# A change to a kernel

A Trainium2 kernel in raw Bass for eight cores. Each change is traced through the code before it is run; then its result is given, and at the end why.

## The inputs

From the reference program:

~~~python
D_MODEL = 2048
BATCH = 1
SEQ = 256
DEPTH = 1
CHUNK = 64
WINDOW = 128
WIN_CHUNKS = WINDOW // CHUNK
BAND = WIN_CHUNKS * CHUNK
ATT_HEAD_DIM = 64
ATT_HEADS = D_MODEL // ATT_HEAD_DIM
ATT_GQA_RATIO = 8
ATT_KV_HEADS = ATT_HEADS // ATT_GQA_RATIO
ATT_GROUP = ATT_HEADS // ATT_KV_HEADS
ATT_WIDTH = ATT_HEADS * ATT_HEAD_DIM
ATT_KV_WIDTH = ATT_KV_HEADS * ATT_HEAD_DIM
RET_HEADS = 8
RET_V_DIM = D_MODEL // RET_HEADS
RET_QK_DIM = RET_V_DIM // 2
RET_QK_WIDTH = RET_HEADS * RET_QK_DIM
RET_V_WIDTH = RET_HEADS * RET_V_DIM
IN_SPLITS = (ATT_WIDTH, ATT_KV_WIDTH, ATT_KV_WIDTH, ATT_WIDTH,
             RET_QK_WIDTH, RET_QK_WIDTH, RET_V_WIDTH, RET_V_WIDTH,
             D_MODEL, D_MODEL)
IN_COLS = sum(IN_SPLITS)
EPS = 1e-6
NEG_INF = -1e30
kernel_name = "hybrid_swa_sink_retention_gated_block"
_drawn_inputs = setup_inputs
def setup_inputs(seed: int = 0) -> dict:
    key = jax.random.key(seed)
    ks = jax.random.split(key, 10)
    f32 = jnp.float32
    x = jax.random.normal(ks[0], (BATCH, SEQ, D_MODEL), f32)
    norm_w = 1.0 + 0.02 * jax.random.normal(ks[1], (DEPTH, D_MODEL), f32)
    w_in = jax.random.normal(ks[2], (DEPTH, D_MODEL, IN_COLS), f32) * D_MODEL ** -0.5
    q_norm_w = 1.0 + 0.02 * jax.random.normal(ks[3], (DEPTH, ATT_HEAD_DIM), f32)
    k_norm_w = 1.0 + 0.02 * jax.random.normal(ks[4], (DEPTH, ATT_HEAD_DIM), f32)
    sinks = 0.5 * jax.random.normal(ks[5], (DEPTH, ATT_HEADS), f32)
    ret_gn_w = 1.0 + 0.02 * jax.random.normal(ks[6], (DEPTH, RET_V_WIDTH), f32)
    w_br_attn = jax.random.normal(ks[7], (DEPTH, ATT_WIDTH, D_MODEL), f32) * ATT_WIDTH ** -0.5
    w_br_ret = jax.random.normal(ks[8], (DEPTH, RET_V_WIDTH, D_MODEL), f32) * RET_V_WIDTH ** -0.5
    w_out = jax.random.normal(ks[9], (DEPTH, D_MODEL, D_MODEL), f32) * D_MODEL ** -0.5
    return {"x": x, "norm_w": norm_w, "w_in": w_in, "q_norm_w": q_norm_w, "k_norm_w": k_norm_w,
            "sinks": sinks, "ret_gn_w": ret_gn_w, "w_br_attn": w_br_attn, "w_br_ret": w_br_ret,
            "w_out": w_out}
def setup_inputs(seed=0):
    import zlib
    import numpy as np
    out = dict(_drawn_inputs(seed))
    spreads = {}
    factors = {'norm_w': 4.142, 'q_norm_w': 8.0, 'k_norm_w': 8.0, 'sinks': 8.0, 'ret_gn_w': 8.0}
    for name, (base, spread) in spreads.items():
        noise = np.random.default_rng([zlib.crc32(name.encode()), seed]).standard_normal(out[name].shape)
        drawn = base * np.exp(spread * noise) if base else spread * noise
        out[name] = __import__('jax').numpy.asarray(drawn.astype(out[name].dtype))
    for name, factor in factors.items():
        out[name] = (out[name] * factor).astype(out[name].dtype)
    return out
~~~

## The kernel

This version passes the check below. Parts that the changes do not touch are left out, as marked.

~~~python
from contextlib import ExitStack
import concourse.bass as bass
from concourse import mybir
P = 128
SEQ = 256
D = 2048
CHUNK = 64
HD = 64
HEADS = D // HD
KV_HEADS = 4
KVW = KV_HEADS * HD
RET_HEADS = 8
RET_QK = 128
RET_V = D // RET_HEADS
EPS = 1e-6
CORES = 8
TILES = SEQ // P
OWN = slice(P - CHUNK, P)
KT = D // P
NB = 512
HALF = D // 2
LH = HEADS // 2
BANK_HEADS = NB // P
RET_PAIRS = RET_HEADS // 2
RET_COLS = RET_HEADS * CHUNK
COL_AQ, COL_KV = 0, D
COL_AZ = COL_KV + 2 * KVW
COL_RQ = COL_AZ + D
COL_RK = COL_RQ + RET_HEADS * RET_QK
COL_RV = COL_RK + RET_HEADS * RET_QK
COL_RZ = COL_RV + D
COL_GA = COL_RZ + D
COL_GR = COL_GA + D
STEPS = 8
WIDE_KT, DEEP_KT = 2, 4
DEEP_UNITS = KT // DEEP_KT
W_Q, W_RQ, W_AZ, W_GA, W_GR, W_RZ = (0, 1), 2, (3, 4), (5, 6), (7, 8), (9, 10)
W_BRA, W_RV, W_BRR, W_OUT, W_END = (11, 12), (13, 14), (15, 16), 17, 18
D_KV, D_RK, D_END = 0, 1, 3
WIDE_PER_DEEP = 8
OUT_PARTS, OUT_KT, OUT_NB = 2, 4, NB // 2
OUT_STEPS = STEPS // OUT_PARTS
_FIRST_WIDE = STEPS + STEPS // 2
UNITS = [("deep", n) for n in range(DEEP_UNITS)] + [("wide", n) for n in range(_FIRST_WIDE)]
for _g in range((D_END - D_RK) * DEEP_UNITS):
    UNITS.append(("deep", DEEP_UNITS + _g))
    UNITS += [("wide", _FIRST_WIDE + WIDE_PER_DEEP * _g + _w) for _w in range(WIDE_PER_DEEP)]
UNITS += [("wide", n) for n in range(sum(kind == "wide" for kind, _ in UNITS), W_END * STEPS)]
OUT_UNITS = STEPS
RING = 8
IN_FLIGHT = 3
W_SLOTS = 2
UNIT_ELEMS = DEEP_KT * NB
T_IDENT, T_DIST, T_SLOPE, T_ZETA = 0, P, 2 * P, 2 * P + LH
T_XI = T_ZETA + TILES * RET_HEADS
T_COLS = T_XI + RET_PAIRS
V_NORM, V_GN, V_Q, V_K, V_SINK = 0, KT, 2 * KT, 2 * KT + 1, 2 * KT + 2
V_COLS = V_SINK + LH
ALU = mybir.AluOpType
ACT = mybir.ActivationFunctionType
AX_X = mybir.AxisListType.X
F32 = mybir.dt.float32
F32R = mybir.dt.float32r
def after_wide(pair):
    return UNITS.index(("wide", STEPS * (pair + 1) - 1))
def after_deep(block):
    return UNITS.index(("deep", DEEP_UNITS * (block + 1) - 1))
def head_place(bank, i):
    return BANK_HEADS * (bank // 2) + i, bank % 2, bank // 2
class StepCount:
    def __init__(self, engine, sem):
        self.engine, self.sem, self.n = engine, sem, 0
    def __call__(self, instruction):
        instruction.then_inc(self.sem, 1)
        self.n += 1
        self.engine.wait_ge(self.sem, self.n)
def hybrid_block_kernel(nc, x, x_own, stream, w_out, vectors, tables, decay, out):
    KV_AT = after_deep(D_KV)
    RSTD_AT = 1
    K_SCALED_AT, K_T_AT = KV_AT + 1, KV_AT + 3
    OLD_AT = [KV_AT + 4 + g for g in range(4)]
    OLD_RSTD_AT = OLD_AT[-1] + 1
    Q_AT = [after_wide(W_Q[p]) for p in range(2)]
    Q_T_AT = Q_AT[1] + 2
    SCORES_AT = [Q_T_AT + 1 + b for b in range(4)]
    P_T_AT = [s + 3 for s in SCORES_AT]
    SINK_AT = SCORES_AT[-1] + 1
    PV_AT = P_T_AT[-1] + 2
    RQ_AT = after_wide(W_RQ)
    RQ_T_AT = RQ_AT + 2
    RK_AT = [after_deep(D_RK + b) for b in range(2)]
    RK_T_AT = [max(RK_AT[0], RQ_T_AT) + 2, RK_AT[1] + 2]
    AZ_AT = [after_wide(W_AZ[p]) for p in range(2)]
    A_T_AT = AZ_AT[1] + 2
    RET_SCORES_AT = max(A_T_AT, RK_T_AT[1]) + 1
    RZ_AT = [after_wide(W_RZ[p]) for p in range(2)]
    GA_AT = [after_wide(W_GA[p]) for p in range(2)]
    GR_AT = [after_wide(W_GR[p]) for p in range(2)]
    X_SPLIT_AT = RK_AT[1] + 1
    A_SPLIT_AT = RET_SCORES_AT + 1
    U_FIRST, U_LAST = A_SPLIT_AT + 2, UNITS.index(("wide", W_RV[0] * STEPS)) - 3
    U_AT = [U_FIRST + (U_LAST - U_FIRST) * c // (KT - 1) for c in range(KT)]
    RV_AT = [after_wide(W_RV[p]) for p in range(2)]
    GR_T_AT = [RV_AT[0] + 4, RV_AT[1] + 2]
    BRA_AT = [after_wide(W_BRA[p]) for p in range(2)]
    BRR_AT = [after_wide(W_BRR[p]) for p in range(2)]
    M_T_AT = [b + 2 for b in BRR_AT]
    OUT_AT = [len(UNITS) - OUT_UNITS + OUT_STEPS * (part + 1) - 1 for part in range(OUT_PARTS)]
    LAST = len(UNITS) - 1
    assert GR_T_AT[0] < UNITS.index(("wide", W_BRR[0] * STEPS)) <= GR_T_AT[1] < UNITS.index(("wide", W_BRR[0] * STEPS + 4))
    assert A_T_AT < UNITS.index(("wide", W_BRA[0] * STEPS))
    SPLIT_AT = {u - 2 if n >= DEEP_UNITS else u - 1: n for u, (kind, n) in enumerate(UNITS) if kind == "deep"}
    with ExitStack() as ctx:
        at = [(nc.sbuf_base + 31) // 32 * 32]
        def region(kb):
            start = at[0]
            at[0] += int(kb * 1024)
            return start
        def sb(name, shape, offset, dt=F32):
            size = 4
            for n in shape[1:]:
                size *= n
            return nc.alloc_sbuf_tensor_at(name, shape, dt, offset=offset), offset + (size + 31) // 32 * 32
# ... lines 124 to 127 left out
        w_raw, _ = sb("w_raw", [P, RING, UNIT_ELEMS], r_ring)
        w_hi, o = sb("w_hi", [P, W_SLOTS, WIDE_KT, NB], r_split, F32R)
        w_lo, o = sb("w_lo", [P, W_SLOTS, WIDE_KT, NB], o, F32R)
        hT_own, _ = sb("hT_own", [P, KT, P], r_hf)
# ... lines 132 to 140 left out
        out_s, o = sb("out_s", [P, NB], o)
        x_s, _ = sb("x_s", [P, TILES, D], r_x)
        uT, _ = sb("uT", [P, KT, RET_COLS], r_x)
        squares, _ = sb("squares", [P, D], r_rkT)
        rkT, _ = sb("rkT", [P, RET_HEADS, SEQ], r_rkT)
        aT_hi, o = sb("aT_hi", [P, TILES, RET_COLS], r_rkT, F32R)
        aT_lo, o = sb("aT_lo", [P, TILES, RET_COLS], o, F32R)
        rk_s, _ = sb("rk_s", [P, TILES, NB], r_rk)
        q_s, _ = sb("q_s", [P, 2, NB], r_q)
        gated_a, _ = sb("gated_a", [P, 2, NB], r_q)
        qT, _ = sb("qT", [P, STEPS, P], r_qT)
        rq_s, _ = sb("rq_s", [P, NB], r_qT)
        gaT, _ = sb("gaT", [P, STEPS, P], r_qT)
        hT_old, _ = sb("hT_old", [P, KT, P], r_scores)
        scores, _ = sb("scores", [P, LH, P], r_scores)
        q_sq, o = sb("q_sq", [P, NB], r_pT)
        kdup, o = sb("kdup", [P, KV_HEADS, 2, HD], o)
        pT, _ = sb("pT", [P, LH, P], r_pT)
        az, o = sb("az", [P, 2, NB], r_gates)
        rz, o = sb("rz", [P, 2, NB], o)
        sig_a, o = sb("sig_a", [P, 2, NB], o)
        sig_r, o = sb("sig_r", [P, 2, NB], o)
        kv_s, o = sb("kv_s", [P, NB], r_rest)
        kT, o = sb("kT", [P, KV_HEADS, P], o)
        rqT, o = sb("rqT", [P, RET_PAIRS, P], o)
        aT, o = sb("aT", [P, TILES, RET_COLS], o)
        decay_s, o = sb("decay_s", [P, RET_COLS], o)
        res, o = sb("res", [P, NB], o)
        tab, o = sb("tab", [P, T_COLS], o)
        vec, o = sb("vec", [P, V_COLS], o)
        ssq, o = sb("ssq", [P, TILES], o)
        rstd_x, o = sb("rstd_x", [P, TILES], o)
        rstd_own, o = sb("rstd_own", [P, 1], o)
        xi_own, o = sb("xi_own", [P, RET_PAIRS], o)
        zeta_x, o = sb("zeta_x", [P, TILES, RET_HEADS], o)
        neg_sink, o = sb("neg_sink", [P, LH], o)
        k_ss, o = sb("k_ss", [P, KV_HEADS], o)
# ... lines 178 to 190 left out
        assert o <= nc.sbuf_usable_end, (o, nc.sbuf_usable_end)
        ident = tab[:, T_IDENT:T_IDENT + P]
        dist = tab[:, T_DIST:T_DIST + P]
        q_col, k_col = vec[:, V_Q:V_Q + 1], vec[:, V_K:V_K + 1]
        sinks = vec[:, V_SINK:V_SINK + LH]
        wide_acc = [ctx.enter_context(nc.psum_tensor(f"wide_acc{p}", [P, NB], F32)) for p in range(2)]
        deep_acc = [ctx.enter_context(nc.psum_tensor(f"deep_acc{t}", [P, NB], F32)) for t in range(TILES)]
        mis = [ctx.enter_context(nc.psum_tensor(f"mis{m}", [P, NB], F32)) for m in range(4)]
        def sem(name):
            return ctx.enter_context(nc.semaphore(name))
        raw_loaded = [sem(f"raw_loaded{s}") for s in range(RING)]
        wide_done, wide_free = sem("wide_done"), [sem("wide_free0"), sem("wide_free1")]
        deep_hi, deep_lo, deep_done, deep_free = sem("deep_hi"), sem("deep_lo"), sem("deep_done"), sem("deep_free")
        x_loaded = [sem(f"x_loaded{n}") for n in range(3)]
        last_loaded, decay_loaded = [sem(f"last_loaded{k}") for k in range(OUT_KT)], sem("decay_loaded")
        tab_loaded, vec_loaded, res_loaded = sem("tab_loaded"), sem("vec_loaded"), sem("res_loaded")
        out_ready, out_stored = sem("out_ready"), sem("out_stored")
        xT_done, h_ready, hT_hi_ready, hT_ready = sem("xT_done"), sem("h_ready"), sem("hT_hi_ready"), sem("hT_ready")
        ssq_ready, var_ready, root_ready = sem("ssq_ready"), sem("var_ready"), sem("root_ready")
        rstd_ready, own_loaded, cols_ready = sem("rstd_ready"), sem("own_loaded"), sem("cols_ready")
        dve_step = sem("dve_step")
        k_staged, kT_done, kT_ready = sem("k_staged"), sem("kT_done"), sem("kT_ready")
        q_staged, qT_done, qT_ready = sem("q_staged"), sem("qT_done"), sem("qT_ready")
        scores_done, max_ready, probs_ready = sem("scores_done"), sem("max_ready"), sem("probs_ready")
        pT_done, pT_ready, pv_done = sem("pT_done"), sem("pT_ready"), sem("pv_done")
        sink_sum, sink_exp = sem("sink_sum"), sem("sink_exp")
        az_sig, gated_a_ready, gaT_done, gaT_ready = sem("az_sig"), sem("gated_a_ready"), sem("gaT_done"), sem("gaT_ready")
        rq_staged, rqT_done, rqT_ready = sem("rq_staged"), sem("rqT_done"), sem("rqT_ready")
        rk_staged, rkT_done, rkT_ready = sem("rk_staged"), sem("rkT_done"), sem("rkT_ready")
        ret_scored, aT_ready, aT_hi_ready, aT_lo_ready = sem("ret_scored"), sem("aT_ready"), sem("aT_hi_ready"), sem("aT_lo_ready")
        x_hi_ready, x_lo_ready, u_done = sem("x_hi_ready"), sem("x_lo_ready"), sem("u_done")
        uT_ready = [sem("uT_even_ready"), sem("uT_odd_ready")]
        rz_sig, gated_r_ready, grT_done, grT_ready = sem("rz_sig"), sem("gated_r_ready"), sem("grT_done"), sem("grT_ready")
        sig_a_ready, sig_r_ready = sem("sig_a_ready"), sem("sig_r_ready")
        merged_ready, mT_done, mT_ready = sem("merged_ready"), sem("mT_done"), sem("mT_ready")
        block = ctx.enter_context(nc.Block())
        @block.sync
        def _(sp):
            def load_unit(u):
                if u >= RING:
                    kind, n = UNITS[u - RING]
                    if kind == "wide":
                        sp.wait_ge(wide_done, n + 1)
                    else:
                        sp.wait_ge(deep_lo, 2 * (n + 1))
                if u >= IN_FLIGHT:
                    landed = u - IN_FLIGHT
                    sp.wait_ge(raw_loaded[landed % RING], 16 * (landed // RING + 1))
                src = stream[u] if u < len(UNITS) - OUT_UNITS else w_out[u - (len(UNITS) - OUT_UNITS)]
                if u < LAST:
                    sp.dma_start(w_raw[:, u % RING, :], src).then_inc(raw_loaded[u % RING], 16)
                    return
                for k in range(OUT_KT):
                    part = slice(k * UNIT_ELEMS // OUT_KT, (k + 1) * UNIT_ELEMS // OUT_KT)
                    sp.dma_start(w_raw[:, u % RING, part], src[:, part]).then_inc(last_loaded[k], 16)
            halves = [slice(n * HALF, (n + 1) * HALF) for n in range(2)]
            sp.dma_start(x_s[:, 1, halves[0]], x[P:SEQ, halves[0]]).then_inc(x_loaded[0], 16)
            sp.dma_start(tab[:, :], tables).then_inc(tab_loaded, 16)
            sp.dma_start(vec[:, :], vectors).then_inc(vec_loaded, 16)
            sp.dma_start(x_s[:, 1, halves[1]], x[P:SEQ, halves[1]]).then_inc(x_loaded[1], 16)
            for u in range(DEEP_UNITS):
                load_unit(u)
            sp.dma_start(x_s[:, 0, :], x[0:P, :]).then_inc(x_loaded[2], 16)
            for u in range(DEEP_UNITS, len(UNITS)):
                load_unit(u)
                if u == Q_T_AT:
                    sp.dma_start(decay_s[OWN, :], decay).then_inc(decay_loaded, 16)
                if u == GR_T_AT[0]:
                    sp.dma_start(res[:, :], x_own).then_inc(res_loaded, 16)
            for part in range(OUT_PARTS):
                cols = slice(part * OUT_NB, (part + 1) * OUT_NB)
                sp.wait_ge(out_ready, part + 1)
                sp.dma_start(out[:, cols], out_s[:, cols]).then_inc(out_stored, 16)
            sp.wait_ge(out_stored, 16 * OUT_PARTS)
        @block.gpsimd
        def _(pool):
            pool.wait_ge(rstd_ready, 1)
            for half in range(2):
                pool.dma_start(rstd_own[half * CHUNK:(half + 1) * CHUNK, :], rstd_x[OWN, 1:2]).then_inc(own_loaded, 16)
        @block.scalar
        def _(act):
            def split_hi(n):
                u = UNITS.index(("deep", n))
                act.wait_ge(raw_loaded[u % RING], 16 * (u // RING + 1))
                for e in range(2):
                    s = 2 * n + e
                    if s >= W_SLOTS:
                        act.wait_ge(deep_done, s - W_SLOTS + 1)
                    nc.scalar.activation(w_hi[:, s % W_SLOTS].rearrange("p k n -> p (k n)"),
                                         w_raw[:, u % RING, e * WIDE_KT * NB:(e + 1) * WIDE_KT * NB],
                                         ACT.Copy).then_inc(deep_hi, 1)
            def h_hi(n, src, tile):
                g = n % 4
                act.wait_ge(h_ready, n + 1)
                nc.scalar.activation(hT_hi[:, 4 * g:4 * g + 4, tile * P:(tile + 1) * P], src[:, 4 * g:4 * g + 4, :],
                                     ACT.Copy).then_inc(hT_hi_ready, 1)
            def sum_squares(tile):
                nc.scalar.activation(squares[:, :], x_s[:, tile, :], ACT.Square,
                                     accum_out=ssq[:, tile:tile + 1]).then_inc(ssq_ready, 1)
            def root_of(n, v):
                act.wait_ge(var_ready, n)
                nc.scalar.activation(root[:, 0:v.shape[-1]], v, ACT.Sqrt).then_inc(root_ready, 1)
            def gate(pair, dst, ready, frees):
                act.wait_ge(wide_done, STEPS * (pair + 1))
                ins = nc.scalar.activation(dst, wide_acc[pair % 2][:, :], ACT.Sigmoid, scale=rstd_own[:, 0:1])
                ins.then_inc(wide_free[pair % 2] if frees else ready, 1)
            def copy4(dst, bank, ready):
                nc.scalar.activation(dst, mis[bank].rearrange("p (c s) -> p c s", s=P), ACT.Copy).then_inc(ready, 1)
            h_hi(0, hT_own, 1)
            split_hi(0)
# ... lines 301 to 303 left out
            for u in range(len(UNITS)):
# ... lines 305 to 310 left out
                if u == K_T_AT:
                    act.wait_ge(kT_done, 1)
                    act.wait_ge(cols_ready, 1)
                    nc.scalar.activation(kT[:, :, :], mis[0].rearrange("p (c s) -> p c s", s=P), ACT.Copy,
                                         scale=k_col).then_inc(kT_ready, 1)
                for g in range(4):
                    if u == OLD_AT[g]:
                        h_hi(4 + g, hT_old, 0)
                        if g == 3:
                            act.wait_ge(ssq_ready, 1)
                            sum_squares(0)
                if u == OLD_RSTD_AT:
# ... lines 323 to 325 left out
                if u == Q_T_AT:
                    act.wait_ge(qT_done, 1)
                    for p in range(2):
                        nc.scalar.activation(qT[:, 4 * p:4 * p + 4, :], mis[p].rearrange("p (c s) -> p c s", s=P),
                                             ACT.Copy, scale=q_col).then_inc(qT_ready, 1)
                for b in range(4):
                    if u == SCORES_AT[b]:
                        act.wait_ge(max_ready, b + 1)
                        for i in range(BANK_HEADS):
                            h = BANK_HEADS * b + i
                            nc.scalar.activation(scores[:, h, :], scores[:, h, :], ACT.Exp, bias=neg_max[:, h:h + 1],
                                                 accum_out=denom[:, h:h + 1]).then_inc(probs_ready, 1)
                    if u == P_T_AT[b]:
                        act.wait_ge(pT_done, b + 1)
                        copy4(pT[:, BANK_HEADS * b:BANK_HEADS * (b + 1), :], b, pT_ready)
                if u == SINK_AT:
                    act.wait_ge(sink_sum, 1)
                    nc.scalar.activation(sink_p[:, :], sink_p[:, :], ACT.Exp).then_inc(sink_exp, 1)
                if u == RQ_T_AT:
                    act.wait_ge(rqT_done, 1)
                    copy4(rqT[:, :, :], 2, rqT_ready)
                for b in range(2):
                    if u == RK_T_AT[b]:
                        act.wait_ge(rkT_done, b + 1)
                        for t, bank in ((0, 3), (1, 2)):
                            copy4(rkT[:, 4 * b:4 * b + 4, t * P:(t + 1) * P], bank, rkT_ready)
                for p in range(2):
                    if u == AZ_AT[p]:
                        act.wait_ge(own_loaded, 32)
                        gate(W_AZ[p], az[:, p, :], az_sig, frees=False)
                    if u == RZ_AT[p]:
# ... lines 357 to 361 left out
                if u == A_T_AT:
                    act.wait_ge(gaT_done, 1)
                    for m in range(2):
                        copy4(gaT[:, 4 * m:4 * m + 4, :], m, gaT_ready)
                if u == X_SPLIT_AT:
                    act.wait_ge(deep_done, 2 * DEEP_UNITS * D_END)
                    for t in range(TILES):
                        nc.scalar.activation(x_hi[:, t, :], x_s[:, t, :], ACT.Copy).then_inc(x_hi_ready, 1)
                if u == A_SPLIT_AT:
                    for t in range(TILES):
                        act.wait_ge(aT_ready, 1 if t == 0 else 3)
                        nc.scalar.activation(aT_hi[:, t, :], aT[:, t, :], ACT.Copy).then_inc(aT_hi_ready, 1)
                for c in range(0, KT, 2):
                    if u == U_AT[c]:
                        act.wait_ge(u_done, c + 1)
                        nc.scalar.activation(uT[:, c, :], deep_acc[0][:, :], ACT.Copy,
                                             scale=vec[:, V_NORM + c:V_NORM + c + 1]).then_inc(uT_ready[0], 1)
                for p in range(2):
                    if u == RV_AT[p]:
                        root_of(5 + p, ret_var[:, 2 * p:2 * p + 2])
                for p in range(2):
                    if u == M_T_AT[p]:
                        act.wait_ge(mT_done, p + 1)
                        copy4(mT[:, 4 * p:4 * p + 4, :], 2 + p, mT_ready)
        @block.vector
        def _(dve):
            step = StepCount(dve, dve_step)
            def split_lo(n):
                u = UNITS.index(("deep", n))
                for e in range(2):
                    s = 2 * n + e
                    dve.wait_ge(deep_hi, s + 1)
                    nc.vector.tensor_tensor(w_lo[:, s % W_SLOTS].rearrange("p k n -> p (k n)"),
                                            w_raw[:, u % RING, e * WIDE_KT * NB:(e + 1) * WIDE_KT * NB],
                                            w_hi[:, s % W_SLOTS].rearrange("p k n -> p (k n)").bitcast(F32),
                                            ALU.subtract).then_inc(deep_lo, 1)
            def h_scaled(n, dst, bank):
                g = n % 4
                dve.wait_ge(xT_done, n + 1)
                nc.vector.tensor_tensor(dst[:, 4 * g:4 * g + 4, :], mis[bank].rearrange("p (c s) -> p c s", s=P),
                                        vec[:, V_NORM + 4 * g:V_NORM + 4 * g + 4].unsqueeze(2).to_broadcast([P, 4, P]),
                                        ALU.mult).then_inc(h_ready, 1)
            def h_lo(n, src, tile):
                g = n % 4
                dve.wait_ge(hT_hi_ready, n + 1)
                part = (slice(None), slice(4 * g, 4 * g + 4), slice(tile * P, (tile + 1) * P))
                nc.vector.tensor_tensor(hT_lo[part], src[:, 4 * g:4 * g + 4, :], hT_hi[part].bitcast(F32),
                                        ALU.subtract).then_inc(hT_ready, 1)
            def rsqrt(n, v, y):
                w = v.shape[-1]
                t = newton[:, 0:w]
                dve.wait_ge(root_ready, n)
                step(nc.vector.reciprocal(y, root[:, 0:w]))
                step(nc.vector.tensor_tensor(t, y, y, ALU.mult))
                step(nc.vector.tensor_tensor(t, t, v, ALU.mult))
                step(nc.vector.tensor_scalar(t, t, -0.5, 1.5, ALU.mult, ALU.add))
                return nc.vector.tensor_tensor(y, y, t, ALU.mult)
            def mean_eps(v, n):
                nc.vector.tensor_scalar(v, v, 1.0 / n, EPS, ALU.mult, ALU.add).then_inc(var_ready, 1)
            def head_squares(src, dst):
                sq = q_sq[:, 0:src.shape[-1]]
                step(nc.vector.tensor_tensor(sq, src, src, ALU.mult))
                step(nc.vector.tensor_reduce(dst, sq.rearrange("p (h d) -> p h d", d=HD), AX_X, ALU.add))
            def wide_scaled(pair, dst):
                dve.wait_ge(wide_done, STEPS * (pair + 1))
                return nc.vector.tensor_scalar(dst, wide_acc[pair % 2][:, :], rstd_own[:, 0:1], None, ALU.mult)
            def deep_scaled(block_no, tile, dst):
                return nc.vector.tensor_scalar(dst, deep_acc[tile][:, :], rstd_x[:, tile:tile + 1], None, ALU.mult)
            def silu(pair, sig, n, dst):
                dve.wait_ge(sig, n)
                return nc.vector.scalar_tensor_tensor(dst, wide_acc[pair % 2][:, :], rstd_own[:, 0:1], dst,
                                                      ALU.mult, ALU.mult)
            dve.wait_ge(vec_loaded, 16)
            nc.vector.tensor_scalar(q_col, q_col, HD ** -0.5, None, ALU.mult).then_inc(cols_ready, 1)
            nc.vector.tensor_scalar(neg_sink[:, :], sinks, -1.0, None, ALU.mult).then_inc(cols_ready, 1)
            h_scaled(0, hT_own, 0)
# ... lines 438 to 445 left out
            for u in range(len(UNITS)):
# ... lines 447 to 470 left out
                if u == OLD_RSTD_AT:
                    dve.wait_ge(ssq_ready, 2)
                    mean_eps(ssq[:, 0:1], D)
                    step(rsqrt(3, ssq[:, 0:1], rstd_x[:, 0:1]))
                    dve.wait_ge(tab_loaded, 16)
                    dve.wait_ge(own_loaded, 32)
                    zeta = tab[:, T_ZETA:T_XI].rearrange("p (t h) -> p t h", t=TILES)
# ... lines 478 to 507 left out
                if u == SINK_AT:
                    dve.wait_ge(max_ready, 4)
                    nc.vector.tensor_tensor(sink_p[:, :], sinks, neg_max[:, :], ALU.add).then_inc(sink_sum, 1)
                    dve.wait_ge(sink_exp, 1)
                    dve.wait_ge(probs_ready, LH)
                    step(nc.vector.tensor_tensor(denom[:, :], denom[:, :], sink_p[:, :], ALU.add))
                    step(nc.vector.reciprocal(denom[:, :], denom[:, :]))
                if u == RQ_AT:
                    dve.wait_ge(wide_done, STEPS * (W_RQ + 1))
                    step(nc.vector.tensor_tensor(
                        rq_s.rearrange("p (j d) -> p j d", d=RET_QK),
# ... lines 519 to 546 left out
                if u == RET_SCORES_AT:
                    dve.wait_ge(ret_scored, 1)
                    dve.wait_ge(decay_loaded, 16)
                    for t, rows in ((0, slice(0, P)), (1, slice(0, P - CHUNK))):
                        w = (rows.stop, RET_HEADS, CHUNK)
                        nc.vector.tensor_tensor(aT[rows, t, :].rearrange("p (h s) -> p h s", s=CHUNK),
                                                mis[2 + t][rows, :].rearrange("p (h s) -> p h s", s=CHUNK),
                                                zeta_x[rows, t, :].unsqueeze(2).to_broadcast(list(w)), ALU.mult
                                                ).then_inc(aT_ready, 1)
                    nc.vector.scalar_tensor_tensor(aT[OWN, 1, :], mis[3][OWN, :], rstd_x[OWN, 1:2], decay_s[OWN, :],
                                                   ALU.mult, ALU.mult).then_inc(aT_ready, 1)
                if u == X_SPLIT_AT:
                    for t in range(TILES):
                        dve.wait_ge(x_hi_ready, t + 1)
                        nc.vector.tensor_tensor(x_lo[:, t, :], x_s[:, t, :], x_hi[:, t, :].bitcast(F32), ALU.subtract
                                                ).then_inc(x_lo_ready, 1)
                if u == A_SPLIT_AT:
                    for t in range(TILES):
                        dve.wait_ge(aT_hi_ready, t + 1)
                        nc.vector.tensor_tensor(aT_lo[:, t, :], aT[:, t, :], aT_hi[:, t, :].bitcast(F32), ALU.subtract
                                                ).then_inc(aT_lo_ready, 1)
                for c in range(1, KT, 2):
                    if u == U_AT[c]:
                        dve.wait_ge(u_done, c + 1)
# ... lines 571 to 576 left out
                for p in range(2):
                    if u == RV_AT[p]:
                        dve.wait_ge(wide_done, STEPS * (W_RV[p] + 1))
                        pair = slice(2 * p, 2 * p + 2)
                        by_head = [slice(i * RET_V, (i + 1) * RET_V) for i in range(2)]
# ... lines 582 to 608 left out
                for p in range(2):
                    if u == BRA_AT[p]:
                        dve.wait_ge(wide_done, STEPS * (W_BRA[p] + 1))
                        dve.wait_ge(wide_free[W_GA[p] % 2], W_GA[p] // 2 + 1)
                        nc.vector.tensor_tensor(ya[:, p, :], wide_acc[W_BRA[p] % 2][:, :], sig_a[:, p, :], ALU.mult
                                                ).then_inc(wide_free[W_BRA[p] % 2], 1)
                    if u == BRR_AT[p]:
                        dve.wait_ge(wide_done, STEPS * (W_BRR[p] + 1))
                        dve.wait_ge(wide_free[W_GR[p] % 2], W_GR[p] // 2 + 1)
                        step(nc.vector.tensor_tensor(merged[:, p, :], wide_acc[W_BRR[p] % 2][:, :], sig_r[:, p, :],
                                                     ALU.mult))
                        dve.sem_inc(wide_free[W_BRR[p] % 2], 1)
                        dve.wait_ge(wide_free[W_BRA[p] % 2], W_BRA[p] // 2 + 1)
                        nc.vector.tensor_tensor(merged[:, p, :], merged[:, p, :], ya[:, p, :], ALU.add
                                                ).then_inc(merged_ready, 1)
                for part in range(OUT_PARTS):
                    if u == OUT_AT[part]:
                        cols = slice(part * OUT_NB, (part + 1) * OUT_NB)
                        dve.wait_ge(res_loaded, 16)
                        dve.wait_ge(wide_done, STEPS * W_OUT + OUT_STEPS * (part + 1))
                        nc.vector.tensor_tensor(out_s[:, cols], wide_acc[(W_OUT + part) % 2][:, 0:OUT_NB], res[:, cols],
                                                ALU.add).then_inc(out_ready, 1)
        @block.tensor
        def _(pe):
            def transposed(dst, src):
                return nc.tensor.transpose(dst, src, ident)
            def transpose4(src, bank):
                for i in range(4):
                    ins = transposed(mis[bank][:, i * P:(i + 1) * P], src[:, i * P:(i + 1) * P])
                return ins
            def transpose_x(n, tile, bank):
                g = n % 4
                transpose4(x_s[:, tile, g * NB:(g + 1) * NB], bank).then_inc(xT_done, 1)
            def deep_products(n):
                block_no, c = n // DEEP_UNITS, n % DEEP_UNITS
# ... lines 644 to 649 left out
                for e in range(2):
# ... lines 651 to 661 left out
                    ins.then_inc(deep_done, 1)
            def own_cols(pair, kt):
                if pair < W_BRA[0]:
                    return hT_own[:, kt, OWN]
                src = gaT if pair in W_BRA else grT if pair in W_BRR else mT
                return src[:, kt % STEPS, (kt // STEPS) * CHUNK:(kt // STEPS + 1) * CHUNK]
            def claim(pair):
                if pair >= 2:
                    pe.wait_ge(wide_free[pair % 2], pair // 2)
            def wide_products(u, n):
# ... lines 672 to 676 left out
                if n == W_RV[0] * STEPS:
                    for s in uT_ready:
                        pe.wait_ge(s, KT // 2)
                if n == W_BRA[0] * STEPS:
                    pe.wait_ge(gaT_ready, 2)
                if pair == W_BRR[0] and c % 4 == 0:
                    pe.wait_ge(grT_ready, c // 4 + 1)
                pe.wait_ge(raw_loaded[u % RING], 16 * (u // RING + 1))
                w = w_raw[:, u % RING, :].rearrange("p (k a n) -> p k a n", k=WIDE_KT, a=2)
                acc = wide_acc[pair % 2]
                for k in range(WIDE_KT):
                    kt = c + STEPS * k
                    first, last = kt == 0, kt == KT - 1
                    if pair in W_RV:
                        for i in range(2):
                            cols = slice(i * RET_V, (i + 1) * RET_V)
                            for a in range(2):
                                h = a * RET_PAIRS + 2 * W_RV.index(pair) + i
                                ins = nc.tensor.matmul(acc[a * CHUNK:(a + 1) * CHUNK, cols],
                                                       uT[:, kt, h * CHUNK:(h + 1) * CHUNK], w[:, k, a, cols],
                                                       start=(first and i == 0), stop=(last and i == 1))
                        continue
                    for a in range(2):
                        ins = nc.tensor.matmul(acc[a * CHUNK:(a + 1) * CHUNK, :], own_cols(pair, kt), w[:, k, a, :],
                                               start=first, stop=last)
                ins.then_inc(wide_done, 1)
            def out_products(u, n):
                part, c = n // OUT_STEPS, n % OUT_STEPS
                if c == 0:
                    claim(W_OUT + part)
                if part == 0:
                    pe.wait_ge(mT_ready, 2 * c // OUT_STEPS + 1)
                if u < LAST:
                    pe.wait_ge(raw_loaded[u % RING], 16 * (u // RING + 1))
                w = w_raw[:, u % RING, :].rearrange("p (k a n) -> p k a n", k=OUT_KT, a=2)
                for k in range(OUT_KT):
                    if u == LAST:
                        pe.wait_ge(last_loaded[k], 16)
                    kt = 2 * c + k % 2 + STEPS * (k // 2)
                    for a in range(2):
                        ins = nc.tensor.matmul(wide_acc[(W_OUT + part) % 2][a * CHUNK:(a + 1) * CHUNK, 0:OUT_NB],
                                               own_cols(W_OUT, kt), w[:, k, a, :],
                                               start=(kt == 0), stop=(kt == KT - 1))
                ins.then_inc(wide_done, 1)
            pe.wait_ge(tab_loaded, 16)
            for n in range(4):
                if n % 2 == 0:
                    pe.wait_ge(x_loaded[n // 2], 16)
                transpose_x(n, 1, n)
            for u, (kind, n) in enumerate(UNITS):
                if kind == "deep":
                    deep_products(n)
                elif u < len(UNITS) - OUT_UNITS:
                    wide_products(u, n)
                else:
                    out_products(u, n - W_OUT * STEPS)
                if u == K_T_AT:
                    pe.wait_ge(k_staged, 2)
# ... lines 735 to 819 left out
def shape_constants(chunk):
    import numpy as np
    masked = np.float32(1e34)
    own, keys = np.arange(CHUNK), np.arange(P)
    dist = np.abs(own[:, None] + CHUNK - keys[None, :]).astype(np.float32)
    if chunk == 0:
        dist[:, 0:CHUNK] = masked
    slopes = -np.exp2(-8.0 * np.arange(1, HEADS + 1, dtype=np.float64) / HEADS).astype(np.float32)
    log_g = np.log(1.0 - np.exp2(-5.0 - np.arange(RET_HEADS, dtype=np.float64)))
    scale = RET_QK ** -0.5
    zeta = np.exp((SEQ - CHUNK - 1 - np.arange(SEQ))[:, None] * log_g) * scale
    zeta = zeta.reshape(TILES, P, RET_HEADS).transpose(1, 0, 2).reshape(P, -1).astype(np.float32)
    xi = np.exp((own + 1)[:, None] * log_g).astype(np.float32)
    xi = np.concatenate([xi[:, 0:RET_PAIRS], xi[:, RET_PAIRS:]])
    apart = np.abs(own[None, :] - own[:, None]) - (own + 1)[None, :]
    decay = np.exp(apart[:, None, :] * log_g[None, :, None]) * scale
    slopes = np.repeat(slopes[head_order()], CHUNK, axis=0)
    tables = [np.eye(P, dtype=np.float32), np.concatenate([dist, dist]), slopes, zeta, xi]
    return np.concatenate(tables, axis=1), decay.reshape(CHUNK, RET_COLS).astype(np.float32)
def head_order():
    import numpy as np
    heads = [2 * chunk + half for b in range(4) for chunk, half, _ in [head_place(b, i) for i in range(BANK_HEADS)]]
    return np.array([heads, [LH + h for h in heads]])
def weight_stream(w_in, w_bra, w_brr):
    import numpy as np
    def wide_pair(w, first, second):
        pair = np.stack([w[:, first:first + NB], w[:, second:second + NB]], axis=1)
        return pair.reshape(WIDE_KT, STEPS, P, 2, NB).transpose(1, 2, 0, 3, 4).reshape(STEPS, P, UNIT_ELEMS)
    def halves(w, col):
        return [wide_pair(w, col + p * NB, col + HALF + p * NB) for p in range(2)]
    wide = halves(w_in, COL_AQ) + [wide_pair(w_in, COL_RQ, COL_RQ + NB)]
    for col in (COL_AZ, COL_GA, COL_GR, COL_RZ):
        wide += halves(w_in, col)
    wide += halves(w_bra, 0) + halves(w_in, COL_RV) + halves(w_brr, 0)
    deep = []
    for col in [COL_KV] + [COL_RK + b * NB for b in range(2)]:
        w = w_in[:, col:col + NB].reshape(DEEP_UNITS, DEEP_KT, P, NB)
        deep.append(w.transpose(0, 2, 1, 3).reshape(DEEP_UNITS, P, UNIT_ELEMS))
    by_kind = {"wide": np.concatenate(wide), "deep": np.concatenate(deep)}
    return np.stack([by_kind[kind][n] for kind, n in UNITS[:-OUT_UNITS]])
def out_stream(w_out, half):
    w = w_out[:, half * HALF:(half + 1) * HALF].reshape(2, OUT_STEPS, 2, P, 2, OUT_PARTS, OUT_NB)
    return w.transpose(5, 1, 3, 0, 2, 4, 6).reshape(OUT_UNITS, P, UNIT_ELEMS)
def build_program(bacc):
    nc = bacc.Bacc("TRN2", target_bir_lowering=False, num_devices=CORES)
    def given(name, shape):
        return nc.dram_tensor(name, shape, F32, kind="ExternalInput").ap()
    x, x_own = given("x", (SEQ, D)), given("x_own", (P, NB))
    stream = given("stream", (len(UNITS) - OUT_UNITS, P, UNIT_ELEMS))
    w_out = given("w_out", (OUT_UNITS, P, UNIT_ELEMS))
    vectors, tables, decay = given("vectors", (P, V_COLS)), given("tables", (P, T_COLS)), given("decay", (CHUNK, RET_COLS))
    out = nc.dram_tensor("out", (P, NB), F32, kind="ExternalOutput").ap()
    hybrid_block_kernel(nc, x, x_own, stream, w_out, vectors, tables, decay, out)
    return nc
def kernel(x, norm_w, w_in, q_norm_w, k_norm_w, sinks, ret_gn_w, w_br_attn, w_br_ret, w_out):
    import numpy as np
    import concourse.bacc as bacc
    from concourse.bass_utils import run_bass_kernel_spmd
    x0 = np.asarray(x)[0]
    stream = weight_stream(np.asarray(w_in)[0], np.asarray(w_br_attn)[0], np.asarray(w_br_ret)[0])
    out_halves = [out_stream(np.asarray(w_out)[0], half) for half in range(2)]
    norm_cols = np.asarray(norm_w)[0].reshape(KT, P).T
    gn_cols = np.asarray(ret_gn_w)[0].reshape(2, STEPS, P).transpose(2, 1, 0).reshape(P, KT)
    q_col, k_col = (np.concatenate([w, w])[:, None] for w in (np.asarray(q_norm_w)[0], np.asarray(k_norm_w)[0]))
    sink_cols = np.repeat(np.asarray(sinks)[0][head_order()], CHUNK, axis=0)
    vectors = np.ascontiguousarray(np.concatenate([norm_cols, gn_cols, q_col, k_col, sink_cols], axis=1))
    in_maps = []
    for core in range(CORES):
        chunk, half = core // 2, core % 2
        seen = CHUNK * (chunk + 1)
        x_seen = np.zeros((SEQ, D), dtype=x0.dtype)
        x_seen[SEQ - seen:] = x0[:seen]
        tables, decay = shape_constants(chunk)
        own = x0[seen - CHUNK:seen, half * HALF:(half + 1) * HALF]
        in_maps.append({"x": x_seen, "x_own": np.concatenate([own[:, :NB], own[:, NB:]]), "stream": stream,
                        "w_out": out_halves[half], "vectors": vectors, "tables": tables, "decay": decay})
    results = run_bass_kernel_spmd(build_program(bacc), in_maps, core_ids=list(range(CORES))).results
    out = np.empty((1, SEQ, D), dtype=x0.dtype)
    for core in range(CORES):
        chunk, half = core // 2, core % 2
        rows = slice(CHUNK * chunk, CHUNK * (chunk + 1))
        for a in range(2):
            out[0, rows, half * HALF + a * NB:half * HALF + (a + 1) * NB] = \
                results[core]["out"][a * CHUNK:(a + 1) * CHUNK]
    return out
~~~

## The check

Each version is built for the chip and then run in the instruction-level simulator with its race detector on. The run must end, and the outputs must be finite and agree with the reference within bounds. A version can fail by a data race, a semaphore race, a deadlock, NaN or inf, wrong values, a read of memory that it has not written, or a refusal by the build. The simulator fills memory that was never written with NaN and refuses most reads of bytes that still belong to an earlier tile. The race detector takes semaphore waits and drains, with what follows from them, as order. Queue order serves between TensorE's matmuls and transposes, except in the row-tile case below; on another engine it does not order a compute instruction's write after an earlier compute instruction's read, whatever the distance. It also counts as data races, when nothing orders them, two engines on one PSUM bank and 32-partition quadrant, reads included; two matmuls from different row tiles of one tiling mode into one bank and quadrant; and two Pool instructions in which different Q7 cores both read or both write the same 16 partitions, the cores being counted from each operand's start partition. A wait on an engine's compute instruction covers its earlier compute instructions. Most reads of SBUF or PSUM bytes last written under another tensor's name are refused, padding included.

## Change 1, to the kernel above

~~~diff
--- before.py
+++ after.py
@@ -74,7 +74,7 @@
         instruction.then_inc(self.sem, 1)
         self.n += 1
         self.engine.wait_ge(self.sem, self.n)
-def hybrid_block_kernel(nc, x, x_own, stream, w_out, vectors, tables, decay, out):
+def hybrid_block_kernel(nc, x, stream, w_out, vectors, tables, decay, out):
     KV_AT = after_deep(D_KV)
     RSTD_AT = 1
     K_SCALED_AT, K_T_AT = KV_AT + 1, KV_AT + 3
@@ -165,7 +165,7 @@
         rqT, o = sb("rqT", [P, RET_PAIRS, P], o)
         aT, o = sb("aT", [P, TILES, RET_COLS], o)
         decay_s, o = sb("decay_s", [P, RET_COLS], o)
-        res, o = sb("res", [P, NB], o)
+        res, o = sb("res", [P, 2, NB], o)
         tab, o = sb("tab", [P, T_COLS], o)
         vec, o = sb("vec", [P, V_COLS], o)
         ssq, o = sb("ssq", [P, TILES], o)
@@ -203,7 +203,7 @@
         deep_hi, deep_lo, deep_done, deep_free = sem("deep_hi"), sem("deep_lo"), sem("deep_done"), sem("deep_free")
         x_loaded = [sem(f"x_loaded{n}") for n in range(3)]
         last_loaded, decay_loaded = [sem(f"last_loaded{k}") for k in range(OUT_KT)], sem("decay_loaded")
-        tab_loaded, vec_loaded, res_loaded = sem("tab_loaded"), sem("vec_loaded"), sem("res_loaded")
+        tab_loaded, vec_loaded, res_ready = sem("tab_loaded"), sem("vec_loaded"), sem("res_ready")
         out_ready, out_stored = sem("out_ready"), sem("out_stored")
         xT_done, h_ready, hT_hi_ready, hT_ready = sem("xT_done"), sem("h_ready"), sem("hT_hi_ready"), sem("hT_ready")
         ssq_ready, var_ready, root_ready = sem("ssq_ready"), sem("var_ready"), sem("root_ready")
@@ -255,8 +255,6 @@
                 load_unit(u)
                 if u == Q_T_AT:
                     sp.dma_start(decay_s[OWN, :], decay).then_inc(decay_loaded, 16)
-                if u == GR_T_AT[0]:
-                    sp.dma_start(res[:, :], x_own).then_inc(res_loaded, 16)
             for part in range(OUT_PARTS):
                 cols = slice(part * OUT_NB, (part + 1) * OUT_NB)
                 sp.wait_ge(out_ready, part + 1)
@@ -556,6 +554,8 @@
                     nc.vector.scalar_tensor_tensor(aT[OWN, 1, :], mis[3][OWN, :], rstd_x[OWN, 1:2], decay_s[OWN, :],
                                                    ALU.mult, ALU.mult).then_inc(aT_ready, 1)
                 if u == X_SPLIT_AT:
+                    nc.vector.tensor_copy(res[OWN, :, :].rearrange("p a n -> p (a n)"), x_s[OWN, 1, 0:HALF]
+                                          ).then_inc(res_ready, 1)
                     for t in range(TILES):
                         dve.wait_ge(x_hi_ready, t + 1)
                         nc.vector.tensor_tensor(x_lo[:, t, :], x_s[:, t, :], x_hi[:, t, :].bitcast(F32), ALU.subtract
@@ -624,10 +624,9 @@
                 for part in range(OUT_PARTS):
                     if u == OUT_AT[part]:
                         cols = slice(part * OUT_NB, (part + 1) * OUT_NB)
-                        dve.wait_ge(res_loaded, 16)
                         dve.wait_ge(wide_done, STEPS * W_OUT + OUT_STEPS * (part + 1))
-                        nc.vector.tensor_tensor(out_s[:, cols], wide_acc[(W_OUT + part) % 2][:, 0:OUT_NB], res[:, cols],
-                                                ALU.add).then_inc(out_ready, 1)
+                        nc.vector.tensor_copy(out_s[:, cols], wide_acc[(W_OUT + part) % 2][:, 0:OUT_NB]
+                                              ).then_inc(out_ready, 1)
         @block.tensor
         def _(pe):
             def transposed(dst, src):
@@ -702,8 +701,13 @@
                 ins.then_inc(wide_done, 1)
             def out_products(u, n):
                 part, c = n // OUT_STEPS, n % OUT_STEPS
+                acc = wide_acc[(W_OUT + part) % 2]
                 if c == 0:
                     claim(W_OUT + part)
+                    pe.wait_ge(res_ready, 1)
+                    for a in range(2):
+                        nc.tensor.matmul(acc[a * CHUNK:(a + 1) * CHUNK, 0:OUT_NB], tab[OWN, OWN],
+                                         res[OWN, a, part * OUT_NB:(part + 1) * OUT_NB], start=True, stop=False)
                 if part == 0:
                     pe.wait_ge(mT_ready, 2 * c // OUT_STEPS + 1)
                 if u < LAST:
@@ -714,9 +718,9 @@
                         pe.wait_ge(last_loaded[k], 16)
                     kt = 2 * c + k % 2 + STEPS * (k // 2)
                     for a in range(2):
-                        ins = nc.tensor.matmul(wide_acc[(W_OUT + part) % 2][a * CHUNK:(a + 1) * CHUNK, 0:OUT_NB],
+                        ins = nc.tensor.matmul(acc[a * CHUNK:(a + 1) * CHUNK, 0:OUT_NB],
                                                own_cols(W_OUT, kt), w[:, k, a, :],
-                                               start=(kt == 0), stop=(kt == KT - 1))
+                                               start=False, stop=(kt == KT - 1))
                 ins.then_inc(wide_done, 1)
             pe.wait_ge(tab_loaded, 16)
             for n in range(4):
@@ -864,35 +868,38 @@
     nc = bacc.Bacc("TRN2", target_bir_lowering=False, num_devices=CORES)
     def given(name, shape):
         return nc.dram_tensor(name, shape, F32, kind="ExternalInput").ap()
-    x, x_own = given("x", (SEQ, D)), given("x_own", (P, NB))
+    x = given("x", (SEQ, D))
     stream = given("stream", (len(UNITS) - OUT_UNITS, P, UNIT_ELEMS))
     w_out = given("w_out", (OUT_UNITS, P, UNIT_ELEMS))
     vectors, tables, decay = given("vectors", (P, V_COLS)), given("tables", (P, T_COLS)), given("decay", (CHUNK, RET_COLS))
     out = nc.dram_tensor("out", (P, NB), F32, kind="ExternalOutput").ap()
-    hybrid_block_kernel(nc, x, x_own, stream, w_out, vectors, tables, decay, out)
+    hybrid_block_kernel(nc, x, stream, w_out, vectors, tables, decay, out)
     return nc
 def kernel(x, norm_w, w_in, q_norm_w, k_norm_w, sinks, ret_gn_w, w_br_attn, w_br_ret, w_out):
     import numpy as np
     import concourse.bacc as bacc
     from concourse.bass_utils import run_bass_kernel_spmd
     x0 = np.asarray(x)[0]
-    stream = weight_stream(np.asarray(w_in)[0], np.asarray(w_br_attn)[0], np.asarray(w_br_ret)[0])
+    own_first = [np.roll(np.arange(D), -half * HALF) for half in range(2)]
+    streams = [weight_stream(np.asarray(w_in)[0][order], np.asarray(w_br_attn)[0], np.asarray(w_br_ret)[0])
+               for order in own_first]
     out_halves = [out_stream(np.asarray(w_out)[0], half) for half in range(2)]
-    norm_cols = np.asarray(norm_w)[0].reshape(KT, P).T
     gn_cols = np.asarray(ret_gn_w)[0].reshape(2, STEPS, P).transpose(2, 1, 0).reshape(P, KT)
     q_col, k_col = (np.concatenate([w, w])[:, None] for w in (np.asarray(q_norm_w)[0], np.asarray(k_norm_w)[0]))
     sink_cols = np.repeat(np.asarray(sinks)[0][head_order()], CHUNK, axis=0)
-    vectors = np.ascontiguousarray(np.concatenate([norm_cols, gn_cols, q_col, k_col, sink_cols], axis=1))
+    vectors = []
+    for order in own_first:
+        norm_cols = np.asarray(norm_w)[0][order].reshape(KT, P).T
+        vectors.append(np.ascontiguousarray(np.concatenate([norm_cols, gn_cols, q_col, k_col, sink_cols], axis=1)))
     in_maps = []
     for core in range(CORES):
         chunk, half = core // 2, core % 2
         seen = CHUNK * (chunk + 1)
         x_seen = np.zeros((SEQ, D), dtype=x0.dtype)
-        x_seen[SEQ - seen:] = x0[:seen]
+        x_seen[SEQ - seen:] = x0[:seen][:, own_first[half]]
         tables, decay = shape_constants(chunk)
-        own = x0[seen - CHUNK:seen, half * HALF:(half + 1) * HALF]
-        in_maps.append({"x": x_seen, "x_own": np.concatenate([own[:, :NB], own[:, NB:]]), "stream": stream,
-                        "w_out": out_halves[half], "vectors": vectors, "tables": tables, "decay": decay})
+        in_maps.append({"x": x_seen, "stream": streams[half],
+                        "w_out": out_halves[half], "vectors": vectors[half], "tables": tables, "decay": decay})
     results = run_bass_kernel_spmd(build_program(bacc), in_maps, core_ids=list(range(CORES))).results
     out = np.empty((1, SEQ, D), dtype=x0.dtype)
     for core in range(CORES):
~~~

### Trace

1. Hunks in order.
 - The signature drops `x_own`.
 - `res` grows from `[P, NB]` (2048 B per partition) to `[P, 2, NB]` (4096 B).
 - `res_loaded` becomes `res_ready`.
 - The SP load of `res` at `GR_T_AT[0]` goes.
 - At `X_SPLIT_AT` VectorE copies `x_s[OWN, 1, 0:HALF]` into `res[OWN]` and increments `res_ready`.
 - The output step becomes a copy from PSUM to `out_s`.
 - `out_products` gets two seed matmuls per part, `tab[OWN, OWN]` against `res`, with `start=True`. The later products take `start=False`.
 - On the host, the features of x, the rows of `w_in` and `norm_w` are rolled by `half * HALF`. Stream and vectors are chosen per half.

2. Host roll. For half 0, `order` is 0..2047. For half 1 it is 1024..2047, then 0..1023. `x_seen` columns, `w_in` rows and `norm_cols` all take the same order. Does anything index the features otherwise? The norm is a sum of squares over all D. The projections contract over D with weights rolled alike. `uT` block c is scaled by `vec[:, V_NORM + c]` and meets RV weights from `w_in`, rolled too. `w_bra`, `w_brr`, `w_out` and `gn_cols` contract over head or model outputs and stay put, and the columns of `w_in` are unmoved. Only the summation order changes. `vectors` is built as a list before the loop and read as `vectors[half]`; `streams[half]` likewise. No shape alters, and `x_own` leaves the declaration and the maps together.

3. Seed content. `x_seen[SEQ - seen:]` puts the core's own 64 rows last: rows 192..255, which is tile 1, partitions 64..127, or `x_s[OWN, 1, :]`. Columns 0..1023 are the core's own half after the roll. The copy leaves `res[64+r, a, n]` = own[r, a*512+n]. `tab[OWN, OWN]` is rows and columns 64..127 of `np.eye(P)` at `T_IDENT = 0`, a 64x64 identity. Part 0 takes n 0..255, part 1 takes 256..511. The output partitions a*64.. hold own[:, a*512 + part*256 + n], the same value the old `x_own` stacking gave. The values agree for both parts.

4. Is x in `x_s` before the copy reads it? The bytes read lie in `halves[0]` of tile 1, guarded by `x_loaded[0]`. `h_scaled(0, hT_own, 0)` on VectorE waits `xT_done` 1. TensorE incremented that after `pe.wait_ge(x_loaded[0], 16)`, since n=0 is even. VectorE runs this before its unit loop, so the load is ordered by semaphores. The name is `x_s` for writer and reader. `x_s` holds raw x; the printed users (squares, transposes, `x_hi`, `x_lo`) only read it.

5. `uT` shares `r_x` with `x_s`. Tile 1's first half is bytes 8192..12287, which are `uT` blocks c=4 and c=5 (2048 B each). Could the write of c=4 by ScalarE or c=5 by VectorE race the copy? Queue order on VectorE would not be enough for the c=5 write. Both wait `u_done` >= c+1. The U products on TensorE are in left-out lines; that they wait `x_lo_ready` is not printed. In the printed code, `x_lo_ready` is incremented by VectorE subtractions issued after the copy, so a wait on either covers it. The x_lo read of the same `x_s` bytes by the later subtraction needs that very chain, and the copy stands ahead of it. Nothing shorter opens.

6. Copy legality and `res` ordering. Operands are 64 partitions starting at 64, fp32, both in SBUF and in one quadrant start; 1024 elements on each side. `res[OWN, :, :].rearrange` merges contiguous dims. `res` gets one write in the kernel and lies in sequence in `r_rest`. TensorE waits `res_ready` >= 1 before each seed; the increment sits on the copy itself, so it fires on completion. Rows 0..63 of `res` are never written; are they read? The seed reads `res[OWN, a, ...]` only, so no NaN enters.

7. Seed matmul legality. `lhsT` is [64, 64] at partition 64, `rhs` is [64, 256] at partition 64, fp32, output 256 columns in one bank, output start partition 0 or 64. The start partitions give row tile 64 and column tile 0 or 64, which match the Trainium skill's tensor engine rule on tile position. `tab` is guarded by `pe.wait_ge(tab_loaded, 16)` early on TensorE.

8. Row tiles. Do seed and products collide in one bank and quadrant? Both seeds are row tile 64, in different column halves. The products have K=128, which is another tiling mode with a single row tile. The check names different row tiles of one tiling mode, and no pair here is that. Earlier users of the bank, the BRR products, are K=128 too. Queue order serves for the rest.

9. Accumulation bits. Trips: part 0, n=0, bank `wide_acc[17 % 2 = 1]`; a=0 clears quadrants 0 and 1, a=1 clears 2 and 3, each over the whole bank. By the Trainium skill's PSUM page, `first_mm` sets the bits of the written columns, so kt=0 with `start=False` adds. Column range 0..255 is the same throughout. A middle trip, c=2: no seed, kt 4, 5, 12, 13, added. Last of part 0, c=3: kt 6, 7, 14, 15, with stop at 15. Part 1 at n=4 has c=0 and seeds `wide_acc[0]`. Since the a=1 seed's clear touches only partitions 64..127, the a=0 sum survives.

10. Bank claims. The seeds follow `claim`: part 0 waits `wide_free[1]` >= 8, met by pairs 1..15; part 1 waits `wide_free[0]` >= 9, pairs 0..16. The last of these are the VectorE reads at `BRR_AT`, whose `sem_inc` follows a step wait. So seeding ahead of the `mT_ready` wait meets no reader. The seeds carry no increment; `wide_done` keeps one per unit, so 136+4 and 136+8 on VectorE still match the last product of each part.

11. Removed parts. `res_loaded` has no remaining printed waiter: its only wait left with the add. SP waits nothing for it. Can the new `res_ready` wait deadlock? The copy is at `RK_AT[1] + 1`, long before the output units, and depends on no later TensorE work. `out_s` is written by `tensor_copy` from PSUM, one PSUM input, fp32 to SBUF; its guard through `out_ready` is unchanged.

12. Space. `res` adds 2048 B per partition; the region lines are left out, so the total cannot be formed. `assert o <= nc.sbuf_usable_end` would stop the build if it no longer fits. This is the unclosed residue.

13. Weighing. No certain fault was met. The riskiest new access is the late read of `x_s` shared with `uT`, closed by `.then_inc(x_lo_ready, 1)` being issued after the copy, ahead of the U products; next come the seeded groups, closed by `start=True` on the two seeds only. A build refusal for space is the main alternative. The forecast is a pass.

Verdict before the run: it passes the check (chance of passing: 86 in 100).

### Result

The version passed the check. It also gave the right result on a Trainium2 chip.

## Why change 1 passed

A near version failed with a data race:

~~~text
PsumBankConflict: PSUM bank conflict (core 0): Activation READ(wide_acc1) and the earlier DVE READ(wide_acc1) both use PSUM bank 1, partitions 0-31, and nothing orders them: the earlier instruction is DVE instruction #174 and engine Activation is only synchronized with DVE instructions through #173.
Prior Instruction I-1152 : DVE TensorCopy wait:S[wide_done]>=140 out=[dt.float32@out_s_62_set:[[512, 128], [1, 128]]] in=[dt.float32@wide_acc1_set:[[512, 128], [1, 128]]]  update:S[out_ready]++1
[cut]
~~~

From that version to this one (the hunks that bear on the fault; 10 others are left out):

~~~diff
--- before.py
+++ after.py
@@ -258,9 +256,7 @@
                 if u == Q_T_AT:
                     sp.dma_start(decay_s[OWN, :], decay).then_inc(decay_loaded, 16)
-                if u == GR_T_AT[0]:
-                    sp.dma_start(res[:, :], x_own).then_inc(res_loaded, 16)
             for part in range(OUT_PARTS):
                 cols = slice(part * OUT_NB, (part + 1) * OUT_NB)
-                sp.wait_ge(out_ready, 2 * (part + 1))
+                sp.wait_ge(out_ready, part + 1)
                 sp.dma_start(out[:, cols], out_s[:, cols]).then_inc(out_stored, 16)
             sp.wait_ge(out_stored, 16 * OUT_PARTS)
@@ -382,10 +378,4 @@
                     if u == RV_AT[p]:
                         root_of(5 + p, ret_var[:, 2 * p:2 * p + 2])
-                for part in range(OUT_PARTS):
-                    if u == OUT_AT[part]:
-                        act.wait_ge(wide_done, STEPS * W_OUT + OUT_STEPS * (part + 1))
-                        nc.scalar.activation(out_s[:, part * OUT_NB + OUT_NB // 2:(part + 1) * OUT_NB],
-                                             wide_acc[(W_OUT + part) % 2][:, OUT_NB // 2:OUT_NB], ACT.Copy
-                                             ).then_inc(out_ready, 1)
                 for p in range(2):
                     if u == M_T_AT[p]:
@@ -632,7 +624,8 @@
                 for part in range(OUT_PARTS):
                     if u == OUT_AT[part]:
+                        cols = slice(part * OUT_NB, (part + 1) * OUT_NB)
                         dve.wait_ge(wide_done, STEPS * W_OUT + OUT_STEPS * (part + 1))
-                        nc.vector.tensor_copy(out_s[:, part * OUT_NB:part * OUT_NB + OUT_NB // 2],
-                                              wide_acc[(W_OUT + part) % 2][:, 0:OUT_NB // 2]).then_inc(out_ready, 1)
+                        nc.vector.tensor_copy(out_s[:, cols], wide_acc[(W_OUT + part) % 2][:, 0:OUT_NB]
+                                              ).then_inc(out_ready, 1)
         @block.tensor
         def _(pe):
~~~

The output drain is the place where this change breaks most easily. Part 0 is read from `wide_acc[1]`, and reads of one bank and quadrant by two engines conflict, even at disjoint columns. The check states that rule, and the Trainium skill's PSUM page measured ScalarE-read against VectorE-read on trn2.

The near version's message names the pair. A VectorE copy, waiting `wide_done>=140` (136 + 4, part 0), and an Activation read of `wide_acc1` share bank 1, partitions 0-31. Its ScalarE block read columns 128 to 255 while VectorE read 0 to 127. Both waited on the same count, and Activation was synchronized only through VectorE #173, not #174.

Here one instruction, `nc.vector.tensor_copy(out_s[:, cols], wide_acc[(W_OUT + part) % 2][:, 0:OUT_NB]`, reads all 256 columns. SP therefore needs only `sp.wait_ge(out_ready, part + 1)`. TensorE meanwhile seeds part 1 in the other bank, `wide_acc[0]`.

The seeded sum holds by code and skill page. Each `start=True` clears only the two quadrants it writes, then sets the bits of columns 0 to 255, so later `start=False` products add. `pe.wait_ge(res_ready, 1)` orders the copied residual before both seeds.

The trace in hindsight. The right outcome rests on steps 3, 9 and 10: seed values, accumulation bits and bank claims all recount correctly (8 odd pairs 1 to 15, 9 even pairs 0 to 16, `wide_done` 140 and 144). Step 11 checks the drain's operands and `out_ready` but not which engines share its bank, which is where the near version failed. Step 5 rested on left-out lines for the U products' waits. Step 12 could not total the space. The pass settles both doubts for the build and the race detector.

To carry over. When a change rewrites how a PSUM result is evacuated, check that only one engine touches each bank and quadrant at a time, or that a wait orders them; disjoint columns and two reads still conflict.
